# Transformer block with windowed attention, bidirectional gated delta rule and feed-forward

A Trainium2 kernel in Tile, and a series of changes to it. Each change is traced through the code, then its result is given.

The kernel normalises and transposes the tokens, projects them through `w_in`, and runs windowed attention beside a gated delta rule that `scan` walks forward and then backward over eight chunks of 128 tokens. Large matrix products use operands split into a high and a low part, so that `mm3` issues three matmuls per product, and the feed-forward layer combines seven block products per pair of column blocks. SBUF tiles come from tags with fixed slot counts (`pg` 24, `pt` 12, `wr` 4, `sc` 4, `wh` and `wl` 3, `dbl` 2), and PSUM from `psA` and `psB` with four slots each. Python generators joined by `weave` set the order in which independent streams are traced. Data dependences, slot releases and a few `issue_after` edges order the engines.

## The inputs

The reference program's inputs, by name, type and shape:

~~~text
x: float32 [1, 1024, 1024]
norm_mix_w: float32 [1, 1024]
w_in: float32 [1, 1024, 2832]
rel_bias: float32 [32, 8]
attn_sink: float32 [1, 8]
conv_w: float32 [1, 5, 1536]
gdn_a_log: float32 [1, 2, 4]
gdn_dt_bias: float32 [1, 2, 4]
gdn_norm_w: float32 [1, 128]
w_out: float32 [1, 1024, 1024]
norm_ffn_w: float32 [1, 1024]
w_ffn_in: float32 [1, 1024, 4096]
w_ffn_out: float32 [1, 4096, 1024]
norm_final_w: float32 [1024]
~~~

## The kernel

This version passes the check below. Parts that the changes do not touch are left out, as marked.

~~~python
import itertools
import numpy as np
import concourse.bass as bass
import concourse.tile as tile
from concourse import mybir
from concourse.masks import make_identity
F32 = mybir.dt.float32
F32R = mybir.dt.float32r
BF16 = mybir.dt.bfloat16
AF = mybir.ActivationFunctionType
ALU = mybir.AluOpType
AX = mybir.AxisListType
P = 128
SEQ = 1024
D = 1024
NT = SEQ // P
NK = D // P
HALF = 512
GH = 4
DFF = 4096
EPS = 1e-6
WINDOW = 128
NBUCKETS = 32
MAXDIST = 128
NEG = -1e30
C_AQ, C_AK, C_AV = 0, 512, 640
C_GQ, C_GK, C_GV, C_Z, C_AB = 768, 1280, 1792, 2304, 2816
SECOND = ("P1", "P2", "P6", "P5", "P7", "P3", "P4")
SECOND_RIGHT = {"P1": "B11", "P2": "B21", "P6": "T2", "P5": "T1", "P7": "T3", "P3": "B22", "P4": "N4"}
def bucket_onehot():
# ... lines 31 to 42 left out
    return out
def weave(*streams):
    live = [[0.0, i, g, w] for i, (g, w) in enumerate(streams)]
    while live:
        s = min(live, key=lambda e: (e[0], e[1]))
        try:
            v = next(s[2])
            s[0] += v / s[3]
            yield v
        except StopIteration:
            live.remove(s)
def run(gen):
    for _ in gen:
        pass
def chain(*gens):
    for g in gens:
        yield from g
class Block:
    def __init__(self, tc, io):
        self.tc, self.nc, self.io = tc, tc.nc, io
        self.n = 0
    def name(self, tag):
        self.n += 1
        return f"{tag}_{self.n}"
    def buf(self, tag, bufs, shape, dt=F32):
        return self.pool.tile(list(shape), dt, name=self.name(tag), tag=tag, bufs=bufs)
    def pg(self, shape=(P, SEQ), dt=F32):
        return self.buf("pg", 24, shape, dt)
    def dbl(self, shape=(P, 2, SEQ), dt=F32):
        return self.buf("dbl", 2, shape, dt)
    def sc(self, shape=(P, SEQ), dt=F32):
        return self.buf("sc", 4, shape, dt)
    def wr(self, shape=(P, 4, 256), dt=F32):
        return self.buf("wr", 4, shape, dt)
    def wh(self, shape=(P, SEQ), dt=F32R):
        return self.buf("wh", 3, shape, dt)
    def wl(self, shape=(P, SEQ), dt=F32R):
        return self.buf("wl", 3, shape, dt)
    def pt(self, shape=(P, HALF), dt=F32):
        return self.buf("pt", 12, shape, dt)
    def small(self, shape, bufs=12, tag="sm", dt=F32):
        return self.few.tile(list(shape), dt, name=self.name(tag), tag=tag, bufs=bufs)
    def ps(self, tag, shape=(P, HALF)):
        return self.psum.tile(list(shape), F32, name=self.name(tag), tag=tag, bufs=4)
    def split(self, raw, h, l, eng=None):
        nc = self.nc
        nc.scalar.copy(out=h, in_=raw)
        (eng or nc.gpsimd).tensor_tensor(out=l, in0=raw, in1=h.bitcast(F32), op=ALU.subtract)
    def mm3(self, ps, wh, wl, xh, xl, first, last, onto=False):
        nc = self.nc
        nc.tensor.matmul(ps, wh, xh, start=first, stop=False, skip_group_check=onto)
        nc.tensor.matmul(ps, wh, xl, start=False, stop=False, skip_group_check=onto)
        return nc.tensor.matmul(ps, wl, xh, start=False, stop=last, skip_group_check=onto)
    def setup(self):
        nc, io, c = self.nc, self.io, self.const
        t = lambda name, shape, dt=F32: c.tile(list(shape), dt, name=name)
        self.ident = t("ident", (P, P))
        make_identity(nc, self.ident)
        self.eps = t("eps", (P, 1))
        nc.gpsimd.memset(self.eps, EPS)
# ... lines 103 to 106 left out
        nc.gpsimd.memset(self.nhalf_exp, -0.5)
        rows = self.sc((77, P))
        for r, src in ((0, io["conv_w"].rearrange("o k (c p) -> (o k c) p", p=P)),
                       (60, io["norm_mix_w"].rearrange("o (k p) -> (o k) p", p=P)),
# ... lines 111 to 118 left out
    def setup2(self):
        nc, io, c = self.nc, self.io, self.const
        t = lambda name, shape, dt=F32: c.tile(list(shape), dt, name=name)
# ... lines 122 to 148 left out
        self.ssk, self.irk, self.rk2 = (self.head.tile([P, GH, NT], F32, name=n) for n in ("ssk", "irk", "rk2"))
        self.ssq = t("ssq", (P, GH, NT))
    def rstd(self, ss, out):
        nc = self.nc
        nc.gpsimd.tensor_scalar(out=ss, in0=ss, scalar1=1.0 / D, scalar2=EPS, op0=ALU.mult, op1=ALU.add)
        nc.gpsimd.tensor_tensor(out=out, in0=ss, in1=self.nhalf_exp[:, :1], op=ALU.pow)
    def load_x(self, t):
        x = self.pg((P, D))
        self.nc.sync.dma_start(out=x, in_=self.io["x"][0, t * P:(t + 1) * P, :])
        return x
    def norm_rows(self, x, dst=None):
        nc = self.nc
        ss, rs = self.small((P, 1)), self.small((P, 1))
        xs = dst if dst is not None else x
        scr = self.pt((P, D), BF16)
        nc.scalar.activation(out=scr, in_=x, func=AF.Square, accum_out=ss)
        self.rstd(ss, rs)
        nc.vector.tensor_scalar(out=xs, in0=x, scalar1=rs, scalar2=None, op0=ALU.mult)
        return xs
    def transpose_row(self, row, i, ps, k):
        self.nc.tensor.transpose(ps[:, i * P:(i + 1) * P], row[:, k * P:(k + 1) * P], self.ident)
    def split_rows(self, ps, w, k, out):
# ... lines 171 to 175 left out
        out.append(t)
    def transpose_split(self, rows, w, pstag, out):
        for k in range(NK):
            ps = self.ps(pstag)
# ... lines 180 to 182 left out
            yield 0.5
    def transpose_first(self, rows, w, out):
        ps = [self.ps("psA" if k < 4 else "psB") for k in range(NK)]
        for i in range(4):
            for k in range(NK):
                self.transpose_row(rows[i], i, ps[k], k)
        for k in range(NK):
            self.split_rows(ps[k], w, k, out)
    def load_w(self, srcs):
        raws = []
        for kh in range(2):
            raw = self.wr()
            for sl, ap in srcs(kh):
                self.nc.sync.dma_start(out=raw[:, :, sl], in_=ap)
            raws.append(raw)
        return raws
    def w_cols(self, w, c0, n):
        return lambda kh: [(slice(0, n), w[kh * 512:(kh + 1) * 512, c0:c0 + n].rearrange("(k p) c -> p k c", p=P))]
    def split_w(self, raws, view):
        h, l = self.wh((P, NK, P)), self.wl((P, NK, P))
        for kh in range(2):
            self.split(view(raws[kh]), h[:, 4 * kh:4 * kh + 4, :], l[:, 4 * kh:4 * kh + 4, :])
        return h, l
    def gemm(self, ws, xs, pstag):
        ps = self.ps(pstag)
        for k in range(NK):
            self.mm3(ps, ws[0][:, k, :], ws[1][:, k, :], xs[k][:, 0], xs[k][:, 1], k == 0, k == NK - 1)
        return ps
    def pair(self, raws, order=None):
        ws = []
        for half in range(2):
            for i in range(2):
                if half == 0:
                    ws.append(self.split_w(raws, lambda r: r[:, :, i * P:(i + 1) * P]))
                yield i, half, self.gemm(ws[i], self.xt[half], "psA")
# ... lines 218 to 247 left out
    def gates(self, ps):
        nc = self.nc
        c = self.const
        mk = lambda name: c.tile([P, NT, 8], F32, name=name)
# ... lines 252 to 302 left out
        self.grow = c.tile([P, GH, P], BF16, name="grow")
# ... lines 304 to 308 left out
    def conv_silu(self, ct, raw, out):
# ... lines 310 to 317 left out
        return acc
    def proj_conv(self, c0, kind, raws=None):
        nc = self.nc
        for p in range(2):
            if raws is None:
                raws = self.load_w(self.w_cols(self.io["w_in"][0], c0 + 256 * p, 256))
            bufs = []
            for i, half, ps in self.pair(raws):
                if half == 0:
                    raw = self.sc((P, SEQ + P))
                    nc.gpsimd.memset(raw[:, 0:2], 0.0)
                    nc.gpsimd.memset(raw[:, SEQ + 2:SEQ + 4], 0.0)
                    bufs.append(raw)
                raw = bufs[i]
                nc.scalar.copy(out=raw[:, 2 + half * HALF:2 + (half + 1) * HALF], in_=ps)
                yield 5.2
                if half == 1:
                    h = 2 * p + i
                    ct = {"q": 0, "k": 4, "v": 8}[kind] + h
                    if kind == "k":
                        if i == 0:
                            both = self.dbl()
                        out = both[:, i]
                    else:
                        out = None if kind == "v" else self.pg()
                    out = self.conv_silu(ct, raw, out)
                    getattr(self, "head_" + kind)(h, out)
            raws = None
    def transposed(self, src, half, tag="psB"):
        nc = self.nc
        ps = self.ps(tag, (P, 4, P))
        for i in range(4):
            o = half * HALF + i * P
            nc.tensor.transpose(ps[:, i, :], src[:, o:o + P], self.ident)
        return ps
# ... lines 353 to 380 left out
    def head_v(self, h, out):
        nc = self.nc
        for half in range(2):
# ... lines 384 to 387 left out
            nc.sync.dma_start(out=self.kvd[sl, :, 1, h, :].rearrange("c t d -> t c d"), in_=v)
    def proj_z(self):
        nc = self.nc
        for p in range(2):
            raws = self.load_w(self.w_cols(self.io["w_in"][0], C_Z + 256 * p, 256))
            for i, half, ps in self.pair(raws):
                z = self.pt()
                nc.scalar.activation(out=z, in_=ps, func=AF.Silu)
                nc.sync.dma_start(out=self.zd[2 * p + i, :, half * HALF:(half + 1) * HALF], in_=z)
                yield 5.2
    def proj_attn(self):
        nc = self.nc
        w = self.io["w_in"][0]
        raws = self.load_w(self.w_cols(w, C_AK, 256))
        lo, up = slice(0, 64), slice(64, 128)
        self.kh, self.kl = [self.pg(dt=F32R) for _ in range(2)], [self.pg(dt=F32R) for _ in range(2)]
        for v, o in enumerate((up, lo)):
            nc.vector.tensor_copy(out=self.kl[v][o, :], in_=self.zero[o, :].to_broadcast([64, SEQ]))
        self.va = self.pg((P, NT, P))
        for i, half, ps in self.pair(raws):
            tok = slice(half * HALF, (half + 1) * HALF)
            t = self.pt()
            nc.vector.tensor_copy(out=t, in_=ps)
            if i == 0:
                swap = self.pt()
                nc.sync.dma_start(out=swap[up, :], in_=t[lo, :])
                nc.sync.dma_start(out=swap[lo, :], in_=t[up, :])
                for v, (r, o) in enumerate(((lo, up), (up, lo))):
                    nc.scalar.copy(out=self.kh[v][r, tok], in_=t[r, :])
                    nc.scalar.copy(out=self.kh[v][o, tok], in_=swap[o, :])
                    nc.gpsimd.tensor_tensor(out=self.kl[v][r, tok], in0=t[r, :], in1=self.kh[v][r, tok].bitcast(F32),
                                            op=ALU.subtract)
            else:
                pv = self.transposed(t, 0)
                nc.vector.tensor_copy(out=self.va[:, 4 * half:4 * half + 4, :], in_=pv)
            yield 5.2
        for kv in range(2):
            raws = self.load_w(self.w_cols(w, C_AQ + 256 * kv, 256))
            for i, half, ps in self.pair(raws):
                q, qh = self.pt(), self.pt(dt=F32R)
                nc.vector.tensor_scalar(out=q, in0=ps, scalar1=0.125, scalar2=None, op0=ALU.mult)
                nc.scalar.copy(out=qh, in_=q)
                nc.gpsimd.tensor_tensor(out=q, in0=q, in1=qh.bitcast(F32), op=ALU.subtract)
                for part, t in enumerate((qh.bitcast(F32), q)):
                    nc.sync.dma_start(out=self.qad[kv, part, i, :, half * HALF:(half + 1) * HALF], in_=t)
                if i == 1 and half == 0:
                    self.qs.append(self.query(0, kv))
                yield 5.2
    def bias_rows(self):
        nc = self.nc
        rb = self.small((NBUCKETS + 1, 8), bufs=1, tag="rb")
        nc.gpsimd.memset(rb[NBUCKETS:NBUCKETS + 1, :], 1.0)
        nc.sync.dma_start(out=rb[0:NBUCKETS, :], in_=self.io["rel_bias"])
        oh = self.pt((NBUCKETS + 1, 512))
        nc.sync.dma_start(out=oh, in_=self.io["onehot"])
        ps = self.ps("psB")
        nc.tensor.matmul(ps[:8, :], rb, oh, start=True, stop=True)
        row = self.pt((8, 512))
        nc.vector.tensor_copy(out=row, in_=ps[:8, :])
        nc.sync.dma_start(out=self.biasd, in_=row.unsqueeze(1).to_broadcast([8, 32, 512]))
    def bias_table(self):
        self.bias = []
        for b in range(4):
            t = self.pg((P, 2, 3 * P))
            for m in range(4):
                src = bass.AP(tensor=self.biasd.tensor,
                              offset=self.biasd.offset + 2 * b * 32 * 512 + P - 1 - 32 * m,
                              ap=[[511, 32], [32 * 512, 2], [1, 3 * P]])
                self.nc.scalar.dma_start(out=t[32 * m:32 * m + 32], in_=src)
            self.bias.append(t)
    def attn_scores(self, n, kv, mx, q, mk):
        nc = self.nc
        lo, hi = max(n - 1, 0), min(n + 2, NT)
# ... lines 461 to 502 left out
    def attn_value(self, n, pts, kbs):
# ... lines 504 to 512 left out
        nc.sync.dma_start(out=self.mad[n], in_=o)
    def query(self, n, kv):
        q = self.pt((P, 4, P), F32R)
        for part in range(2):
            o = 64 * (kv ^ part)
            src = self.qad[kv, part, :, :, n * P:(n + 1) * P].rearrange("i (g c) t -> c (i g) t", c=64)
            self.nc.sync.dma_start(out=q[o:o + 64].bitcast(F32), in_=src)
        return q
# ... lines 521 to 542 left out
    def prep(self):
        nc = self.nc
        self.diag = [self.pg((P, 32, 32)) for _ in range(2)]
        for c in range(NT):
            sl = slice(c * P, (c + 1) * P)
            gg, kq = self.ps("psB", (P, GH, P)), self.ps("psB", (P, GH, P))
            for h in range(GH):
                nc.tensor.matmul(gg[:, h, :], self.kT[h][:, sl], self.kT[h][:, sl], start=True, stop=True)
            for h in range(GH):
                nc.tensor.matmul(kq[:, h, :], self.kT[h][:, sl], self.qT[h][:, sl], start=True, stop=True)
            for d in range(2):
                dec, at = self.pt((P, GH, P)), self.pt((P, GH, P))
                rows = self.ps("psB", (P, GH, P))
                i = 2 * c + d
                nc.tensor.matmul(rows, self.selb[:, i:i + 1].to_broadcast([P, P]), self.grow, start=True, stop=False)
                nc.tensor.matmul(rows, self.identb, self.maskb[d].unsqueeze(1).to_broadcast([P, GH, P]),
                                 start=False, stop=True)
                for h in range(GH):
                    i = 4 * d + h
                    nc.scalar.activation(out=dec[:, h, :], in_=rows[:, h, :], func=AF.Exp,
                                         bias=self.ngc[:, c, i:i + 1])
                for h in range(GH):
                    i = 4 * d + h
                    nc.vector.scalar_tensor_tensor(out=at[:, h, :], in0=dec[:, h, :],
                                                   scalar=self.cc[:, c, i:i + 1], in1=gg[:, h, :],
                                                   op0=ALU.mult, op1=ALU.mult)
                for q in range(4):
                    r = slice(32 * q, 32 * q + 32)
                    nc.scalar.copy(out=self.diag[d][r, :, 4 * c:4 * c + 4].rearrange("p i h -> p h i"),
                                   in_=at[r, :, r])
                nc.sync.dma_start(out=self.atd[c, :, d], in_=at)
                nc.vector.tensor_tensor(out=dec, in0=dec, in1=kq, op=ALU.mult)
                nc.sync.dma_start(out=self.pd[c, :, d], in_=dec)
                yield 1.5
    def eliminate(self):
        nc = self.nc
        m, t = self.dbl((P, 2, 32, 32)), self.dbl((P, 2, 32, 32))
        for d in range(2):
            nc.vector.transpose(out=m[:, d].rearrange("p a b -> p b a") if d else m[:, d], in_=self.diag[d])
        nc.gpsimd.memset(t.rearrange("p d a b -> p (d a b)"), 0.0)
        nc.gpsimd.memset(t.rearrange("p d a b -> p d (a b)")[:, :, 0:1024:33], 1.0)
        elim = self.pt((P, 2 * 256))
        yield 1.1
        for k in range(31):
            rr, xx = slice(k + 1, 32), slice(0, k + 1)
            nr, nx = 31 - k, k + 1
            tmp = elim[:, :2 * nr * nx].rearrange("p (d a b) -> p d a b", d=2, a=nr)
            nc.vector.tensor_tensor(out=tmp, in0=m[:, :, rr, k:k + 1].to_broadcast([P, 2, nr, nx]),
                                    in1=t[:, :, k:k + 1, xx].to_broadcast([P, 2, nr, nx]), op=ALU.mult)
            nc.vector.tensor_tensor(out=t[:, :, rr, xx], in0=t[:, :, rr, xx], in1=tmp, op=ALU.subtract)
            yield 0.8
        self.tdiag = t
    def diag_blocks(self):
        nc = self.nc
        for d in range(2):
            a, b = self.sc((P, 32, 32)), self.sc((P, 32, 32))
            nc.vector.transpose(out=b, in_=self.tdiag[:, d])
            nc.vector.transpose(out=a, in_=self.tdiag[:, d].rearrange("p i x -> p x i"))
            self.ct[d], self.ctt[d] = (b, a) if d else (a, b)
            yield 2.4
    def invert(self, tt, steps):
# ... lines 604 to 611 left out
        for i in steps:
# ... lines 613 to 615 left out
            for d in range(2):
# ... lines 617 to 621 left out
                nc.gpsimd.memset(tt[d][i].rearrange("p c h x -> p (c h x)"), 0.0)
            t = [flat(tt[d][i]) for d in range(2)]
            def diagonal(d):
                for q in range(4):
                    out, src = t[d][blk(q), :, blk(q)], ctt[d][blk(q), :, ns].rearrange("p x n -> p n x")
                    nc.vector.tensor_copy(out=out, in_=src) if d else nc.scalar.copy(out=out, in_=src)
            px = self.ps("psB", (P, 8, 32))
            for n in range(8):
                for j in range(2):
                    for d in range(2):
                        s, e = pairs[d][j]
                        nc.tensor.matmul(px[blk(e), n, :], at[d][blk(s), n, blk(e)], ct[d][blk(s), :, 8 * i + n],
                                         start=True, stop=True)
            x32 = self.pt((P, 8, 32))
            moved = nc.scalar.copy(out=x32, in_=px)
            yield 1.4
            diagonal(1)
            pyt, py = self.ps("psB", (P, 8, 32)), self.ps("psB", (P, 8, 32))
            for n in range(8):
                for j in range(2):
                    for d in range(2):
                        s, e = pairs[d][j]
                        nc.tensor.matmul(pyt[blk(s), n, :], x32[blk(e), n, :], ctt[d][blk(e), :, 8 * i + n],
                                         start=True, stop=True)
                for d in range(2):
                    e = sub[d][1]
                    nc.tensor.matmul(py[blk(e), n, :], ctt[d][blk(e), :, 8 * i + n], x32[blk(e), n, :],
                                     start=True, stop=True)
            t64 = self.pt((P, 8, 64))
            for d in range(2):
# ... lines 652 to 655 left out
                for q in (a, b):
                    c = slice(32 * (q % 2), 32 * (q % 2) + 32)
                    nc.scalar.copy(out=t64[blk(q), :, c], in_=ct[d][blk(q), :, ns].rearrange("p x n -> p n x"))
                nc.gpsimd.memset(t64[blk(a), :, 32 * (b % 2):32 * (b % 2) + 32], 0.0)
                nc.vector.tensor_scalar(out=t64[blk(b), :, 32 * (a % 2):32 * (a % 2) + 32], in0=py[blk(b)], scalar1=-1.0,
                                        scalar2=None, op0=ALU.mult)
            yield 2.4
            with self.tc.issue_after(moved.ins):
                diagonal(0)
            px = self.ps("psB", (P, 8, 64))
            for n in range(8):
                for d in range(2):
                    s, e = ends[d]
                    nc.tensor.matmul(px[e, n, :], at[d][s, n, e], t64[s, n, :], start=True, stop=True)
            xs = self.pt((P, 8, 64))
            nc.scalar.copy(out=xs, in_=px)
            yield 1.8
            py = self.ps("psB", (P, 8, 64))
            for n in range(8):
                for d in range(2):
                    s, e = ends[d]
                    nc.tensor.matmul(py[s, n, :], xs[e, n, :], t[d][e, n, e], start=True, stop=True)
            for d in range(2):
                s, e = ends[d]
                nc.vector.tensor_scalar(out=t[d][s, :, e], in0=py[s], scalar1=-1.0, scalar2=None, op0=ALU.mult)
            yield 1.8
    def scan(self, d, tt, between={}):
        nc = self.nc
        order = range(NT) if d == 0 else range(NT - 1, -1, -1)
        groups = [slice(a, a + 2) for a in range(0, GH, 2)]
        state = None
        for step, c in enumerate(order):
            if step in between:
                yield from between[step]
            if d == 0 and c % 2 == 0:
                self.kc[c // 2], self.qc[c // 2] = self.pg((P, GH, 2 * P)), self.pg((P, GH, 2 * P))
                for t, dr in ((self.kc, self.ktd), (self.qc, self.qtd)):
                    nc.sync.dma_start(out=t[c // 2], in_=dr[:, :, c * P:(c + 2) * P].rearrange("h p t -> p h t"))
                if c % 4 == 0:
                    both = self.dbl((P, 2, 2, GH, P))
                self.o[c // 2] = both[:, c // 2 % 2]
            kT, qT, o = self.kc[c // 2], self.qc[c // 2], self.o[c // 2][:, c % 2]
            sl = slice(c % 2 * P, (c % 2 + 1) * P)
            first, last = step == 0, step == NT - 1
            ta, tb = self.sc((P, 2, GH, P)), self.sc((P, 2, GH, P))
            k, r, new, vn = ta[:, 0], ta[:, 1], tb[:, 1], tb[:, 0]
            if last:
                nc.sync.dma_start(out=r, in_=self.kvd[c, :, 1])
            else:
# ... lines 705 to 707 left out
            def product(g, left, right):
                ps = self.ps("psB", (P, 2, P))
                for h in range(g.start, g.stop):
                    nc.tensor.matmul(ps[:, h - g.start, :], left(h), right[:, h, :], start=True, stop=True)
                return ps
            def heads(g):
                return [(h, h - g.start, 4 * d + h) for h in range(g.start, g.stop)]
            def col(a, g):
                return a[:, c, 4 * d + g.start:4 * d + g.stop].unsqueeze(2).to_broadcast([P, 2, P])
# ... lines 717 to 738 left out
            for g in groups:
                if not first:
                    ps = product(g, lambda h: qT[:, h, sl], state)
                    for h, j, i in heads(g):
# ... lines 743 to 745 left out
                        else:
                            nc.vector.scalar_tensor_tensor(out=o[:, h, :], in0=ps[:, j, :],
                                                           scalar=self.egc[:, c, i:i + 1], in1=o[:, h, :],
                                                           op0=ALU.mult, op1=ALU.add)
                ps = product(g, lambda h: pmat[:, h, :], vn)
                if d == 0 and first:
                    nc.vector.tensor_copy(out=o[:, g], in_=ps)
                else:
                    nc.vector.tensor_tensor(out=o[:, g], in0=o[:, g], in1=ps, op=ALU.add)
            if not last:
                state = new
            if d == 1:
                self.scanned.add(c)
            yield 2.6
    def load_wout(self, part, ks=range(4)):
        nc = self.nc
        w = self.io["w_out"][0]
        for k in (4 * part + i for i in ks):
            raw = self.pg()
            h, l = (self.wh(), self.wl()) if k < 3 else (self.pg(dt=F32R), self.pg(dt=F32R))
            if k < 4:
                for kv in range(2):
                    r = (4 * kv + k) * 64
                    nc.sync.dma_start(out=raw[64 * kv:64 * kv + 64, :], in_=w[r:r + 64, :])
            else:
                nc.sync.dma_start(out=raw, in_=w[k * P:(k + 1) * P, :])
            nc.scalar.copy(out=h, in_=raw)
            for eng, sl in ((nc.gpsimd, slice(0, 512)), (nc.vector, slice(512, 1024))):
                eng.tensor_tensor(out=l[:, sl], in0=raw[:, sl], in1=h[:, sl].bitcast(F32), op=ALU.subtract)
            self.wo[part][k % 4] = (h, l)
            yield 0.1
    def out_gemm(self, h, mh, ml, wo):
        nc = self.nc
        for nh in range(2):
            sl = slice(nh * HALF, (nh + 1) * HALF)
            ps = self.ps("psA")
            for j, k in enumerate((3, 0, 1, 2)):
                m = self.mm3(ps, mh[:, k, :], ml[:, k, :], wo[k][0][:, sl], wo[k][1][:, sl], j == 0, j == 3)
            self.summing = m.ins
            nc.vector.tensor_tensor(out=h[:, sl], in0=h[:, sl], in1=ps, op=ALU.add)
            yield 2.6
    def out_attn(self):
        while len(self.wo[0]) < 4:
            yield 0.5
        for c in range(NT - 1, -1, -1):
            mix = self.wr((P, 4, P))
            self.nc.sync.dma_start(out=mix, in_=self.mad[c].rearrange("p (g q) -> p g q", g=4))
            mh, ml = self.pt((P, 4, P), F32R), self.pt((P, 4, P), F32R)
            self.split(mix, mh, ml)
            self.h[c] = self.load_x(c)
            yield from self.out_gemm(self.h[c], mh, ml, self.wo[0])
    def out_gdn(self, c):
        nc = self.nc
        mix, zc = self.wr((P, GH, P)), self.wr((P, 2, GH, P))
        nc.sync.dma_start(out=zc[:, 0], in_=self.zd[:, :, c * P:(c + 1) * P].rearrange("h p t -> p h t"))
        o = self.o[c // 2][:, c % 2]
        so, f = self.small((P, GH)), self.small((P, GH))
        scr = self.small((P, P), bufs=2, tag="scr")
        for h in range(GH):
            nc.scalar.activation(out=scr, in_=o[:, h, :], func=AF.Square, accum_out=so[:, h:h + 1])
        s2 = self.sq2[:, :, c]
        nc.vector.tensor_tensor(out=so, in0=so, in1=s2, op=ALU.mult)
        nc.vector.tensor_scalar(out=so, in0=so, scalar1=1.0 / P, scalar2=EPS, op0=ALU.mult, op1=ALU.add)
        nc.vector.reciprocal(out=so, in_=so)
        nc.vector.tensor_tensor(out=so, in0=so, in1=s2, op=ALU.mult)
        nc.gpsimd.tensor_tensor(out=f, in0=so, in1=self.half_exp[:, 0:4], op=ALU.pow)
        nc.vector.tensor_tensor(out=zc[:, 1], in0=o, in1=f.unsqueeze(2).to_broadcast([P, GH, P]), op=ALU.mult)
        ps = self.ps("psA", (P, GH, P))
        with self.tc.issue_after(self.summing):
            for h in range(GH):
                nc.tensor.transpose(ps[:, h, :], zc[:, 1, h, :], self.ident)
        nc.vector.scalar_tensor_tensor(out=mix, in0=ps, scalar=self.w_gdn, in1=zc[:, 0], op0=ALU.mult, op1=ALU.mult)
        mh, ml = self.pt((P, GH, P), F32R), self.pt((P, GH, P), F32R)
        self.split(mix, mh, ml)
        return mh, ml
    def out_all(self, chunks):
        while len(self.wo[1]) < 4:
            yield 0.5
        ready, coming = [], list(chunks)
        for c in chunks:
            while c not in self.scanned:
                yield 0.5
            while coming and coming[0] in self.scanned and len(ready) < (3 if coming[0] else 2):
                ready.append(self.out_gdn(coming.pop(0)))
            if self.summed:
                self.norm_h(self.summed[-1])
            yield from self.out_gemm(self.h[c], *ready.pop(0), self.wo[1])
            self.nc.sync.dma_start(out=self.hd[c], in_=self.h[c])
            self.summed.append(c)
    def out_and_tokens(self, out):
        tokens, blocks = self.tokens_second(), iter((0, 1, 2, 2, 2, 1))
        for v in out:
            yield v
            if v > 1:
                yield from itertools.islice(tokens, next(blocks, 0))
        yield from tokens
    def norm_h(self, c):
        self.rows[c] = self.norm_rows(self.h[c], self.sc((P, D)) if c < 4 else None)
    def norm_half(self, half):
        for c in range(4 * half + 3, 4 * half - 1, -1):
            if c not in self.rows:
                self.norm_h(c)
    def token_block(self, rows, k):
        ps = self.ps("psB")
        with self.tc.issue_after(self.summing):
            for i in range(4):
                self.transpose_row(rows[i], i, ps, k)
        return ps
    def operand(self, name, raw, dve):
        if name == "T2":
            if len(self.X[name]) % 2 == 0:
                self.t2 = self.dbl((P, 2, 2, HALF), F32R)
            t = self.t2[:, len(self.X[name]) % 2]
        else:
            t = self.pg((P, 2, HALF), F32R)
        self.nc.scalar.copy(out=t[:, 0], in_=raw)
        (self.nc.vector if dve else self.nc.gpsimd).tensor_tensor(out=t[:, 1], in0=raw, in1=t[:, 0].bitcast(F32),
                                                                  op=ALU.subtract)
        self.X[name].append(t)
    def tokens_second(self):
        nc = self.nc
        rows = [self.rows[4 + i] for i in range(4)]
        self.b12, self.t3 = [], []
        for k in range(4):
            if k % 2 == 0:
                both = self.dbl((P, 2, 2, HALF))
            b12, t3 = both[:, k % 2, 0], both[:, k % 2, 1]
            ps = self.token_block(rows, k)
            nc.scalar.activation(out=b12, in_=ps, func=AF.Copy, scale=self.w_ffn[:, k:k + 1])
            yield 0.5
            ps = self.token_block(rows, 4 + k)
            self.split_rows(ps, self.w_ffn, 4 + k, self.X["B22"])
            nc.vector.scalar_tensor_tensor(out=t3, in0=ps, scalar=self.w_ffn[:, 4 + k:5 + k], in1=b12, op0=ALU.mult,
                                           op1=ALU.subtract)
            if k:
                self.operand("T3", self.t3[k - 1], k % 2)
            self.b12.append(b12)
            self.t3.append(t3)
            yield 0.5
        self.operand("T3", self.t3[3], 0)
# ... lines 886 to 914 left out
    def load_w1(self, g):
        return self.load_w(self.w_cols(self.io["w_ffn_in"][0], 256 * g, 256))
    PRODUCTS = {"P1": ("A11", "B11", "wh"), "P2": ("A12", "B21", "wl"), "P6": ("S2", "T2", "sc"),
                "P5": ("S1", "N1", "sc"), "P7": ("S3", "T3", "wh"), "P3": ("S4", "B22", "wl"),
                "P4": ("A22", "N4", "sc")}
    def columns(self, raws, early=0):
        nc, v = self.nc, self.nc.vector
        a = {f"A{i + 1}{kh + 1}": raws[kh][:, :, i * P:(i + 1) * P] for i in range(2) for kh in range(2)}
        ops = {}
        def take(*names):
            for p in names:
                src, _, tag = self.PRODUCTS[p]
                t = getattr(self, tag)((P, 2, 4, P), F32R)
                self.split(a[src], t[:, 0], t[:, 1])
                ops[p] = t
        a["S1"] = self.pt((P, 4, P))
        v.scalar_tensor_tensor(out=a["S1"], in0=a["A21"], scalar=-1.0, in1=a["A22"], op0=ALU.mult, op1=ALU.subtract)
        a["S3"] = a["A21"]
        v.tensor_tensor(out=a["S3"], in0=a["A11"], in1=a["A21"], op=ALU.subtract)
        if early:
            take("P7")
        if early == 2:
            a["S2"], a["S4"] = self.pt((P, 4, P)), self.pt((P, 4, P))
        else:
            take("P1", "P2")
            a["S2"], a["S4"] = a["A11"], a["A12"]
        v.scalar_tensor_tensor(out=a["S2"], in0=a["S1"], scalar=-1.0, in1=a["A11"], op0=ALU.mult, op1=ALU.subtract)
        v.tensor_tensor(out=a["S4"], in0=a["A12"], in1=a["S2"], op=ALU.subtract)
        if early:
            take("P3")
            return ops, take
        take("P6", "P5", "P7", "P3", "P4")
        return ops
    def product(self, ps, ops, p, first=True):
        x, o = self.X[self.PRODUCTS[p][1]], ops[p]
        for k in range(4):
            self.mm3(ps, o[:, 0, k], o[:, 1, k], x[k][:, 0], x[k][:, 1], first and k == 0, k == 3, not first)
    def add_to(self, in0, in1, out=None):
        out = in1 if out is None else out
        self.nc.vector.tensor_tensor(out=out, in0=in0, in1=in1, op=ALU.add)
        return out
    def copied(self, ps):
        t = self.pt()
        self.nc.scalar.copy(out=t, in_=ps)
        return t
    def act(self, c):
# ... lines 961 to 963 left out
    def keep(self, g, p, t):
        self.nc.scalar.dma_start(out=self.sd[g, SECOND.index(p)], in_=t)
    def early(self, ops):
        d, c = self.ps("psA"), self.ps("psA")
        self.product(d, ops, "P7")
# ... lines 969 to 972 left out
        ops["early"] = d, c, x7
    def pair_products(self, g, ops, then={}):
        v = self.nc.vector
        tag = "psB" if "early" in ops else ("psA", "psB")[g % 2]
# ... lines 977 to 1015 left out
        self.keep(g, "P3", s4)
    def load_second(self, n, part):
        out = []
        for k in range(4):
            t = (self.wr if part == 0 else (self.wh, self.wl, self.sc, self.sc)[k])((P, 2, HALF), F32)
            f = (2 * (4 * n + k) + part) * P
            self.nc.sync.dma_start(out=t, in_=self.io["w_ffn_out"][0, f:f + P, :].rearrange("p (h c) -> p h c", h=2))
            out.append({f"B{part + 1}{h + 1}": t[:, h] for h in range(2)})
        return out
# ... lines 1025 to 1049 left out
    def load_h(self, half, side):
        sl = slice(side * HALF, (side + 1) * HALF)
        for t in range(4 * half, 4 * half + 4):
            self.nc.sync.dma_start(out=self.h[t][:, sl], in_=self.hd[t][:, sl])
    def second_products(self, n, p, left, right, banks, last):
        nc = self.nc
        bank, tag = {"P1": ("a", "psA"), "P2": ("b", "psB"), "P5": ("c", "psB"), "P7": ("d", "psA"), "P6": ("a", None),
# ... lines 1057 to 1105 left out
    def build(self):
        tc, nc = self.tc, self.nc
        with (
            tc.tile_pool(name="head", bufs=1) as self.head,
            tc.tile_pool(name="pool", bufs=1) as self.pool,
            tc.tile_pool(name="const", bufs=1) as self.const,
            tc.tile_pool(name="few", bufs=1) as self.few,
            tc.tile_pool(name="psum", bufs=1, space=bass.MemoryType.PSUM) as self.psum,
            tc.tile_pool(name="dram", bufs=1, space=bass.MemoryType.DRAM) as dram,
        ):
            d = lambda name, shape: dram.tile(list(shape), F32, name=name)
            self.biasd = d("biasd", (8, 32, 512))[:]
            self.hd, self.sd = d("hd", (NT, P, D))[:], d("sd", (DFF // 256, 7, P, HALF))[:]
            self.gcd = dram.tile([3, 64, P], BF16, name="gcd")[:]
# ... lines 1120 to 1125 left out
    def phases(self):
# ... lines 1127 to 1137 left out
        for half in range(2):
# ... lines 1139 to 1143 left out
            else:
                run(weave((itertools.islice(k, 2), 10.4),
                          (self.transpose_split(rows, self.w_mix, "psB", self.xt[half]), 4.0)))
                next(ab)
        run(ab)
        run(k)
        run(self.proj_conv(C_GQ, "q"))
        self.sq2 = self.const.tile([P, GH, NT], F32, name="sq2")
        nc.vector.tensor_scalar(out=self.sq2, in0=self.ssq, scalar1=EPS, scalar2=float(P), op0=ALU.add, op1=ALU.mult)
        nc.vector.reciprocal(out=self.sq2, in_=self.sq2)
        self.bias_rows()
        tt = [[None] * 4, [None] * 4]
        self.ct, self.ctt = [None, None], [None, None]
        self.kc, self.qc = [None] * 4, [None] * 4
        self.qs = []
        self.wo, self.hnt, self.scanned, self.summed, self.rows = [{}, {}], [None, None], set(), [], {}
        run(weave((chain(self.proj_conv(C_GV, "v"), self.proj_z(), self.proj_attn()), 145.0),
                  (chain(self.prep(), self.eliminate(), self.diag_blocks(), self.invert(tt, (0, 1))), 100.0)))
        self.bias_table()
        self.X = {n: [] for n in ("B11", "B21", "B22", "N1", "T2", "T3", "N4")}
        cols, rest = {}, {}
        def output():
            yield from self.attention()
            yield from self.out_attn()
            cols[0], rest[0] = self.columns(self.load_w1(0), 1)
            out = self.out_all(range(NT - 1, -1, -1))
            while len(self.summed) < 4:
                yield next(out)
            yield from self.out_and_tokens(out)
        w_attn = {3: self.load_wout(0, (0,)), 5: self.load_wout(0, (1,)), 7: self.load_wout(0, (3,))}
        w_gdn = {1: self.load_wout(1, (0,)), 2: self.load_wout(1, (1, 2)), 4: self.load_wout(1, (3,))}
        run(weave((output(), 100.0),
                  (chain(self.invert(tt, (2, 3)), self.scan(0, tt[0], w_attn), self.load_wout(0, (2,)),
                         self.scan(1, tt[1], w_gdn)), 95.0)))
        ng = DFF // 256
        self.norm_half(0)
        cols[1], rest[1] = self.columns(self.load_w1(1), 2)
        run(weave((chain(self.early(cols[0]), self.early(cols[1])), 10.0), (self.tokens_first(), 12.0)))
        rest[0]("P6", "P5", "P4")
        steps = [(n, p) for n in range(ng // 4) for p in SECOND]
        ops, banks, w2 = {}, {}, {}
        def prepare(i):
            n, p = steps[i]
            if p == "P1" and n:
                w2[n] = self.load_second(n, 0)
                for a, b in zip(w2[n], self.load_second(n, 1)):
                    a.update(b)
            ops[i] = self.second_operands(n, w2[n], p)
        def after_p6():
            both = [self.dbl((P, 2, D)) for _ in range(2)]
            self.h[0:4] = [both[i // 2][:, i % 2] for i in range(4)]
            self.load_h(0, 0)
            for a, b in zip(w2[0], self.load_second(0, 1)):
                a.update(b)
        def after_p3():
            self.h[4:8] = [self.pg((P, D)) for _ in range(4)]
            self.u2 = [self.pg((P, 2, HALF)) for _ in range(2)]
            prepare(1)
        for g in range(ng):
            then = {}
            if g == 0:
                rest[1]("P1", "P2", "P6", "P5", "P4")
            elif g + 1 < ng:
                cols[g + 1] = self.columns(self.load_w1(g + 1))
            else:
                w2[0] = self.load_second(0, 0)
                then = {"P2": lambda: prepare(0), "P6": after_p6, "P3": after_p3}
            self.pair_products(g, cols.pop(g), then)
        for i, (n, p) in enumerate(steps):
            if 0 < i and i + 1 < len(steps):
                prepare(i + 1)
            if 0 < i < 4:
                self.load_h(*((1, 1), (0, 1), (1, 0))[i - 1])
            last = n == ng // 4 - 1
            if last and p == "P1":
                self.w_fin = self.wl((P, D), F32)
                nc.sync.dma_start(out=self.w_fin, in_=self.io["norm_final_w"].unsqueeze(0).to_broadcast([P, D]))
            self.second_products(n, p, *ops.pop(i), banks, last)
_INS = ["x", "norm_mix_w", "w_in", "rel_bias", "attn_sink", "conv_w", "gdn_a_log", "gdn_dt_bias", "gdn_norm_w", "w_out",
        "norm_ffn_w", "w_ffn_in", "w_ffn_out", "norm_final_w"]
def kernel(**inputs):
    import concourse.bacc as bacc
    from concourse.bass_utils import run_bass_kernel_spmd
    nc = bacc.Bacc("TRN2", target_bir_lowering=False, num_devices=1)
    arrays = {f"in_{n}": np.ascontiguousarray(inputs[n]) for n in _INS}
    arrays["in_onehot"] = bucket_onehot()
    io = {n[3:]: nc.dram_tensor(n, a.shape, mybir.dt.from_np(a.dtype), kind="ExternalInput").ap()
          for n, a in arrays.items()}
    io["out"] = nc.dram_tensor("out", (1, SEQ, D), F32, kind="ExternalOutput").ap()
# ... lines 1233 to 1237 left out
~~~

## The check

Each version is built for the chip and then run in the instruction-level simulator with its race detector on. The run must end, and the outputs must be finite and agree with the reference within bounds. A version can fail by a data race (a PSUM bank conflict among them), a semaphore race, a deadlock, NaN or inf, wrong values, a read of memory that it has not written, or a refusal by the build. The simulator fills memory that was never written with NaN and refuses most reads of bytes that still belong to an earlier tile. Tile gives a tile its slot at its first write; tiles of one tag take their slots in the order in which the code first writes them, while other ready work may be reordered; a deadlock over slots is found when the kernel is built.

## Change 1, to the kernel above

~~~diff
--- before.py
+++ after.py
@@ -92,7 +92,7 @@
         nc = self.nc
         nc.tensor.matmul(ps, wh, xh, start=first, stop=False, skip_group_check=onto)
         nc.tensor.matmul(ps, wh, xl, start=False, stop=False, skip_group_check=onto)
-        return nc.tensor.matmul(ps, wl, xh, start=False, stop=last, skip_group_check=onto)
+        nc.tensor.matmul(ps, wl, xh, start=False, stop=last, skip_group_check=onto)
     def setup(self):
         nc, io, c = self.nc, self.io, self.const
         t = lambda name, shape, dt=F32: c.tile(list(shape), dt, name=name)
@@ -756,6 +756,8 @@
                 state = new
             if d == 1:
                 self.scanned.add(c)
+                if last:
+                    self.gdn_ready()
             yield 2.6
     def load_wout(self, part, ks=range(4)):
         nc = self.nc
@@ -780,8 +782,7 @@
             sl = slice(nh * HALF, (nh + 1) * HALF)
             ps = self.ps("psA")
             for j, k in enumerate((3, 0, 1, 2)):
-                m = self.mm3(ps, mh[:, k, :], ml[:, k, :], wo[k][0][:, sl], wo[k][1][:, sl], j == 0, j == 3)
-            self.summing = m.ins
+                self.mm3(ps, mh[:, k, :], ml[:, k, :], wo[k][0][:, sl], wo[k][1][:, sl], j == 0, j == 3)
             nc.vector.tensor_tensor(out=h[:, sl], in0=h[:, sl], in1=ps, op=ALU.add)
             yield 2.6
     def out_attn(self):
@@ -811,9 +812,8 @@
         nc.gpsimd.tensor_tensor(out=f, in0=so, in1=self.half_exp[:, 0:4], op=ALU.pow)
         nc.vector.tensor_tensor(out=zc[:, 1], in0=o, in1=f.unsqueeze(2).to_broadcast([P, GH, P]), op=ALU.mult)
         ps = self.ps("psA", (P, GH, P))
-        with self.tc.issue_after(self.summing):
-            for h in range(GH):
-                nc.tensor.transpose(ps[:, h, :], zc[:, 1, h, :], self.ident)
+        for h in range(GH):
+            nc.tensor.transpose(ps[:, h, :], zc[:, 1, h, :], self.ident)
         nc.vector.scalar_tensor_tensor(out=mix, in0=ps, scalar=self.w_gdn, in1=zc[:, 0], op0=ALU.mult, op1=ALU.mult)
         mh, ml = self.pt((P, GH, P), F32R), self.pt((P, GH, P), F32R)
         self.split(mix, mh, ml)
@@ -821,24 +821,18 @@
     def out_all(self, chunks):
         while len(self.wo[1]) < 4:
             yield 0.5
-        ready, coming = [], list(chunks)
         for c in chunks:
             while c not in self.scanned:
                 yield 0.5
-            while coming and coming[0] in self.scanned and len(ready) < (3 if coming[0] else 2):
-                ready.append(self.out_gdn(coming.pop(0)))
+            self.gdn_ready()
             if self.summed:
                 self.norm_h(self.summed[-1])
-            yield from self.out_gemm(self.h[c], *ready.pop(0), self.wo[1])
+            yield from self.out_gemm(self.h[c], *self.ready.pop(0), self.wo[1])
             self.nc.sync.dma_start(out=self.hd[c], in_=self.h[c])
             self.summed.append(c)
-    def out_and_tokens(self, out):
-        tokens, blocks = self.tokens_second(), iter((0, 1, 2, 2, 2, 1))
-        for v in out:
-            yield v
-            if v > 1:
-                yield from itertools.islice(tokens, next(blocks, 0))
-        yield from tokens
+    def gdn_ready(self):
+        while len(self.ready) < 3 and self.coming and self.coming[0] in self.scanned:
+            self.ready.append(self.out_gdn(self.coming.pop(0)))
     def norm_h(self, c):
         self.rows[c] = self.norm_rows(self.h[c], self.sc((P, D)) if c < 4 else None)
     def norm_half(self, half):
@@ -847,9 +841,8 @@
                 self.norm_h(c)
     def token_block(self, rows, k):
         ps = self.ps("psB")
-        with self.tc.issue_after(self.summing):
-            for i in range(4):
-                self.transpose_row(rows[i], i, ps, k)
+        for i in range(4):
+            self.transpose_row(rows[i], i, ps, k)
         return ps
     def operand(self, name, raw, dve):
         if name == "T2":
@@ -864,6 +857,8 @@
         self.X[name].append(t)
     def tokens_second(self):
         nc = self.nc
+        self.norm_half(1)
+        yield 5.0
         rows = [self.rows[4 + i] for i in range(4)]
         self.b12, self.t3 = [], []
         for k in range(4):
@@ -1157,6 +1152,7 @@
         self.kc, self.qc = [None] * 4, [None] * 4
         self.qs = []
         self.wo, self.hnt, self.scanned, self.summed, self.rows = [{}, {}], [None, None], set(), [], {}
+        self.ready, self.coming = [], list(range(NT - 1, -1, -1))
         run(weave((chain(self.proj_conv(C_GV, "v"), self.proj_z(), self.proj_attn()), 145.0),
                   (chain(self.prep(), self.eliminate(), self.diag_blocks(), self.invert(tt, (0, 1))), 100.0)))
         self.bias_table()
@@ -1166,10 +1162,10 @@
             yield from self.attention()
             yield from self.out_attn()
             cols[0], rest[0] = self.columns(self.load_w1(0), 1)
-            out = self.out_all(range(NT - 1, -1, -1))
+            out = self.out_all(list(self.coming))
             while len(self.summed) < 4:
                 yield next(out)
-            yield from self.out_and_tokens(out)
+            yield from weave((out, 20.0), (self.tokens_second(), 9.0))
         w_attn = {3: self.load_wout(0, (0,)), 5: self.load_wout(0, (1,)), 7: self.load_wout(0, (3,))}
         w_gdn = {1: self.load_wout(1, (0,)), 2: self.load_wout(1, (1, 2)), 4: self.load_wout(1, (3,))}
         run(weave((output(), 100.0),
~~~

The change drops the `issue_after` edges on `self.summing`, shares `ready` and `coming` through `gdn_ready`, which scan's last step also calls, and weaves `tokens_second` with `out_all`. Two things are to be checked: whether `list(self.coming)` still names all eight chunks, matching `self.ready`, when `output()` calls `out_all`, and whether the `dbl` tiles of `tokens_second` can get slots once `out_gdn` has read `self.o`.

`self.coming` starts as 7 to 0. `out_attn` cannot pass `while len(self.wo[0]) < 4` until `load_wout(0, (2,))`, traced after the forward scan. From there the printed lines of the chain have 0.1 + 0.4 + 7 × 2.6 = 18.7 of yields before scan's last step, a clock of 0.20 at weight 95.0. `out_attn` yields 16 × 2.6, a clock of 0.416 at weight 100.0. So scan's `self.gdn_ready()` runs first and pops 7, 6 and 5. `list(self.coming)` then names only 4, 3, 2, 1, 0.

The fourth entry of `self.summed` is chunk 1. The same `next(out)` goes on to c = 0 and traces `out_gdn(1)`, the last reader of `self.o`. The `dbl` tiles of `tokens_second` come later, so that place holds.

`self.hd[c]` is stored only inside the loop over `chunks`, so chunks 5, 6 and 7 are never stored. `load_h(0, 0)` reads stored chunks. `load_h(1, 1)` then reads chunk 5, which holds the simulator's NaN fill. Chunk 4 also receives chunk 7's mix from `self.ready.pop(0)`, a wrong but finite sum that only the final comparison would show.

Verdict: it produces NaN or inf.

Result: the version produced NaN or inf.

~~~text
NonfiniteError: hd_73 has 65536 nan elements, 100%
~~~

## Change 2, to the kernel above

~~~diff
--- before.py
+++ after.py
@@ -1,3 +1,4 @@
+import contextlib
 import itertools
 import numpy as np
 import concourse.bass as bass
@@ -86,8 +87,14 @@
         return self.psum.tile(list(shape), F32, name=self.name(tag), tag=tag, bufs=4)
     def split(self, raw, h, l, eng=None):
         nc = self.nc
-        nc.scalar.copy(out=h, in_=raw)
-        (eng or nc.gpsimd).tensor_tensor(out=l, in0=raw, in1=h.bitcast(F32), op=ALU.subtract)
+        a = nc.scalar.copy(out=h, in_=raw)
+        b = (eng or nc.gpsimd).tensor_tensor(out=l, in0=raw, in1=h.bitcast(F32), op=ALU.subtract)
+        return [a.ins, b.ins]
+    def behind(self, instructions):
+        stack = contextlib.ExitStack()
+        for i in instructions:
+            stack.enter_context(self.tc.issue_after(i))
+        return stack
     def mm3(self, ps, wh, wl, xh, xl, first, last, onto=False):
         nc = self.nc
         nc.tensor.matmul(ps, wh, xh, start=first, stop=False, skip_group_check=onto)
@@ -794,9 +801,15 @@
             self.split(mix, mh, ml)
             self.h[c] = self.load_x(c)
             yield from self.out_gemm(self.h[c], mh, ml, self.wo[0])
-    def out_gdn(self, c):
-        nc = self.nc
-        mix, zc = self.wr((P, GH, P)), self.wr((P, 2, GH, P))
+            if c in (2, 0):
+                while self.coming[0] not in self.scanned:
+                    yield 0.5
+                self.scaled.append(self.out_scaled(self.coming.pop(0)))
+            if c == 1:
+                self.ready.append(self.out_gated(*self.scaled.pop(0)))
+    def out_scaled(self, c):
+        nc = self.nc
+        zc = self.wr((P, 2, GH, P))
         nc.sync.dma_start(out=zc[:, 0], in_=self.zd[:, :, c * P:(c + 1) * P].rearrange("h p t -> p h t"))
         o = self.o[c // 2][:, c % 2]
         so, f = self.small((P, GH)), self.small((P, GH))
@@ -810,6 +823,10 @@
         nc.vector.tensor_tensor(out=so, in0=so, in1=s2, op=ALU.mult)
         nc.gpsimd.tensor_tensor(out=f, in0=so, in1=self.half_exp[:, 0:4], op=ALU.pow)
         nc.vector.tensor_tensor(out=zc[:, 1], in0=o, in1=f.unsqueeze(2).to_broadcast([P, GH, P]), op=ALU.mult)
+        return c, zc
+    def out_gated(self, c, zc):
+        nc = self.nc
+        mix = zc[:, 1]
         ps = self.ps("psA", (P, GH, P))
         with self.tc.issue_after(self.summing):
             for h in range(GH):
@@ -821,15 +838,16 @@
     def out_all(self, chunks):
         while len(self.wo[1]) < 4:
             yield 0.5
-        ready, coming = [], list(chunks)
         for c in chunks:
-            while c not in self.scanned:
-                yield 0.5
-            while coming and coming[0] in self.scanned and len(ready) < (3 if coming[0] else 2):
-                ready.append(self.out_gdn(coming.pop(0)))
+            while self.coming and c - self.coming[0] < 3:
+                while self.coming[0] not in self.scanned:
+                    yield 0.5
+                self.scaled.append(self.out_scaled(self.coming.pop(0)))
+            while self.scaled and c - self.scaled[0][0] < 2:
+                self.ready.append(self.out_gated(*self.scaled.pop(0)))
             if self.summed:
                 self.norm_h(self.summed[-1])
-            yield from self.out_gemm(self.h[c], *ready.pop(0), self.wo[1])
+            yield from self.out_gemm(self.h[c], *self.ready.pop(0), self.wo[1])
             self.nc.sync.dma_start(out=self.hd[c], in_=self.h[c])
             self.summed.append(c)
     def out_and_tokens(self, out):
@@ -925,7 +943,7 @@
             for p in names:
                 src, _, tag = self.PRODUCTS[p]
                 t = getattr(self, tag)((P, 2, 4, P), F32R)
-                self.split(a[src], t[:, 0], t[:, 1])
+                ops["split"] = self.split(a[src], t[:, 0], t[:, 1])
                 ops[p] = t
         a["S1"] = self.pt((P, 4, P))
         v.scalar_tensor_tensor(out=a["S1"], in0=a["A21"], scalar=-1.0, in1=a["A22"], op0=ALU.mult, op1=ALU.subtract)
@@ -939,11 +957,12 @@
             take("P1", "P2")
             a["S2"], a["S4"] = a["A11"], a["A12"]
         v.scalar_tensor_tensor(out=a["S2"], in0=a["S1"], scalar=-1.0, in1=a["A11"], op0=ALU.mult, op1=ALU.subtract)
-        v.tensor_tensor(out=a["S4"], in0=a["A12"], in1=a["S2"], op=ALU.subtract)
+        s4 = v.tensor_tensor(out=a["S4"], in0=a["A12"], in1=a["S2"], op=ALU.subtract)
         if early:
             take("P3")
             return ops, take
         take("P6", "P5", "P7", "P3", "P4")
+        ops["split"].append(s4.ins)
         return ops
     def product(self, ps, ops, p, first=True):
         x, o = self.X[self.PRODUCTS[p][1]], ops[p]
@@ -1157,6 +1176,7 @@
         self.kc, self.qc = [None] * 4, [None] * 4
         self.qs = []
         self.wo, self.hnt, self.scanned, self.summed, self.rows = [{}, {}], [None, None], set(), [], {}
+        self.scaled, self.ready, self.coming = [], [], list(range(NT - 1, -1, -1))
         run(weave((chain(self.proj_conv(C_GV, "v"), self.proj_z(), self.proj_attn()), 145.0),
                   (chain(self.prep(), self.eliminate(), self.diag_blocks(), self.invert(tt, (0, 1))), 100.0)))
         self.bias_table()
@@ -1189,6 +1209,9 @@
                 for a, b in zip(w2[n], self.load_second(n, 1)):
                     a.update(b)
             ops[i] = self.second_operands(n, w2[n], p)
+        def prepare_behind(i):
+            with self.behind(last_split):
+                prepare(i)
         def after_p6():
             both = [self.dbl((P, 2, D)) for _ in range(2)]
             self.h[0:4] = [both[i // 2][:, i % 2] for i in range(4)]
@@ -1198,7 +1221,7 @@
         def after_p3():
             self.h[4:8] = [self.pg((P, D)) for _ in range(4)]
             self.u2 = [self.pg((P, 2, HALF)) for _ in range(2)]
-            prepare(1)
+            prepare_behind(1)
         for g in range(ng):
             then = {}
             if g == 0:
@@ -1207,11 +1230,12 @@
                 cols[g + 1] = self.columns(self.load_w1(g + 1))
             else:
                 w2[0] = self.load_second(0, 0)
-                then = {"P2": lambda: prepare(0), "P6": after_p6, "P3": after_p3}
+                last_split = cols[g]["split"]
+                then = {"P2": lambda: prepare_behind(0), "P6": after_p6, "P3": after_p3}
             self.pair_products(g, cols.pop(g), then)
         for i, (n, p) in enumerate(steps):
             if 0 < i and i + 1 < len(steps):
-                prepare(i + 1)
+                (prepare_behind if n == 0 else prepare)(i + 1)
             if 0 < i < 4:
                 self.load_h(*((1, 1), (0, 1), (1, 0))[i - 1])
             last = n == ng // 4 - 1
~~~

The change splits `out_gdn` into `out_scaled` and `out_gated`, starts them inside `out_attn`, and issues early second-product operands behind the last first-product split. Two things are to be checked: whether the four `wr` slots suffice for the held `zc` tiles beside the raws of `load_w1(0)`, and whether the `prepare_behind` edges leave every instruction that frees a slot for `last_split` able to run.

`load_w1(0)` holds two of four `wr` slots, because `rest[0]("P6", "P5", "P4")` reads its raws after `tokens_first`. Before it, `out_attn` traced `out_scaled` for 7, `out_gated` for 7, and `out_scaled` for 6, leaving one `zc`. In `out_all`, c = 7 adds the `zc` of 5 and then gates 6; c = 6 adds 4 and gates 5; the bounds 3 and 2 keep that step. `mix = zc[:, 1]` takes no slot, and its write needs `ps`, so it follows the transposes that read `zc[:, 1]`. Two raws and two `zc` tiles make four, and `self.ready` fills in the order 7 to 0.

`last_split` is the scalar copy and GpSimd subtract of `P4` plus the vector `S4`, traced by `columns` in pass g = 14. Each group takes three `sc` tiles of four slots, so `P4` waits for group 14's products to release theirs. `pair_products` for g = 14 is traced before the first `prepare_behind`, in pass 15. The edges bind only scalar, vector and GpSimd instructions of `prepare`, so nothing that frees the slot stands behind `last_split`.

Verdict: it passes the check.

Result: the version passed the check.

## Change 3, to the kernel above

~~~diff
--- before.py
+++ after.py
@@ -847,9 +847,8 @@
                 self.norm_h(c)
     def token_block(self, rows, k):
         ps = self.ps("psB")
-        with self.tc.issue_after(self.summing):
-            for i in range(4):
-                self.transpose_row(rows[i], i, ps, k)
+        for i in range(4):
+            self.transpose_row(rows[i], i, ps, k)
         return ps
     def operand(self, name, raw, dve):
         if name == "T2":
@@ -864,6 +863,8 @@
         self.X[name].append(t)
     def tokens_second(self):
         nc = self.nc
+        self.norm_half(1)
+        yield 5.0
         rows = [self.rows[4 + i] for i in range(4)]
         self.b12, self.t3 = [], []
         for k in range(4):
~~~

The change removes the `issue_after` ordering from `token_block` and makes `tokens_second` begin with `norm_half(1)` and an added yield. Two things are to be checked: whether rows 4 to 7 are each summed, stored to `hd` and normalised in place exactly once before their transposes, and whether the unordered transposes and shifted token blocks still get their `psB` and `dbl` slots without a deadlock.

`out_all` traces `out_gemm` for c, then the store to `self.hd[c]`, then `self.summed.append(c)`; the next chunk calls `self.norm_h(self.summed[-1])`. The fourth entry of `self.summed` is chunk 4, and the same `next(out)` normalises it at c = 3. `blocks` gives 0 steps after chunk 3's second half and 1 after chunk 2's first. By then rows 4 to 7 are in `self.rows`, so `if c not in self.rows` makes `norm_half(1)` trace nothing. The store reads `self.h[c]` before the in-place write, and the transposes read the result.

The added yield uses that one step, so k = 0 is traced after chunk 2's second half and k = 2 after chunk 1's second half. The first `dbl` tile can take the slot of chunks 4 to 7, whose last `out_gdn` came earlier. The second follows `out_gdn(0)`, traced at the start of c = 1. The eight `psB` tiles are written in code order and emptied into those tiles and `self.X["B22"]`, while `out_gdn` uses `psA`. Dropping an ordering edge adds no wait, so no circle forms.

Verdict: it passes the check.

Result: the version passed the check.
